# A change to a kernel

A Trainium2 kernel in Tile for eight cores. Each change is traced through the code before it is run; then its result is given, and at the end why.

## The inputs

From the reference program:

~~~python
D_MODEL = 1024
BATCH = 1
SEQ = 1024
DEPTH = 1
D_PLE = 256
RWKV_WIDTH = D_MODEL // 2
HEAD_SIZE = 64
N_HEADS = RWKV_WIDTH // HEAD_SIZE
POOL_WIDTH = D_MODEL - RWKV_WIDTH
POOL_WINDOWS = (2, 4, 8, 16)
N_POOL_GROUPS = len(POOL_WINDOWS)
POOL_GROUP = POOL_WIDTH // N_POOL_GROUPS
DECAY_LORA = 64
AAA_LORA = 64
GATE_LORA = 128
RWKV_SPLITS = (RWKV_WIDTH, 2 * RWKV_WIDTH, 3 * RWKV_WIDTH, 3 * RWKV_WIDTH + DECAY_LORA, 3 * RWKV_WIDTH + DECAY_LORA + AAA_LORA)
RWKV_IN = 3 * RWKV_WIDTH + DECAY_LORA + AAA_LORA + GATE_LORA
IN_WIDTH = RWKV_IN + POOL_WIDTH
D_FF = -(-8 * D_MODEL // (3 * 256)) * 256
ALPHA = (2.0 * DEPTH) ** 0.25
BETA = (8.0 * DEPTH) ** -0.25
LN_EPS = 1e-5
GN_EPS = 1e-5 * HEAD_SIZE
kernel_name = 'hybrid_rwkv7_pool_deepnorm'
~~~

The reference program's inputs, by name, type and shape, before any split over the cores:

~~~text
x: bfloat16 [1, 1024, 1024]
p: bfloat16 [1, 1, 1024, 256]
ln_in_g: bfloat16 [1024]
ln_in_b: bfloat16 [1024]
w_in: bfloat16 [1, 1024, 2304]
mu_shift: bfloat16 [1, 1792]
w0: bfloat16 [1, 512]
wl_up: bfloat16 [1, 64, 512]
a0: bfloat16 [1, 512]
al_up: bfloat16 [1, 64, 512]
gl_up: bfloat16 [1, 128, 512]
k_k: bfloat16 [1, 512]
k_a: bfloat16 [1, 512]
r_k: bfloat16 [1, 8, 64]
lnx_g: bfloat16 [1, 512]
lnx_b: bfloat16 [1, 512]
pool_w: bfloat16 [1, 4, 128, 128]
pool_scale: bfloat16 [1, 512]
w_out: bfloat16 [1, 1024, 1024]
ln1_g: bfloat16 [1, 1024]
ln1_b: bfloat16 [1, 1024]
ffn_gate: bfloat16 [1, 1024, 2816]
ffn_up: bfloat16 [1, 1024, 2816]
ffn_down: bfloat16 [1, 2816, 1024]
pl_proj: bfloat16 [1, 256, 1024]
pl_gate: bfloat16 [1, 1024, 1024]
ln2_g: bfloat16 [1, 1024]
ln2_b: bfloat16 [1, 1024]
~~~

## The kernel

This version passes the check below. Parts that the changes do not touch are left out, as marked.

~~~python
import ml_dtypes
import numpy as np
import concourse.bass as bass
from concourse import mybir
from concourse.kernels.custom_comms.mesh import tile_mesh_alltoall_device
from contextlib import ExitStack
AF = mybir.ActivationFunctionType
OP = mybir.AluOpType
BF = mybir.dt.bfloat16
F32 = mybir.dt.float32
ALL = ("core_a", "core_b", "hbm")
GROUPS = [list(range(8))]
CDEC = float(np.exp(-0.5))
ALPHA = float(2.0 ** 0.25)
# ... lines 15 to 18 left out
WIDE = ("ident", "rst", "up_s", "up_i", "cen", "ones")
HALF = ("id64", "us64", "u1", "l2", "l4", "l8", "l16", "l32")
def input_shard_spec():
    return {
# ... lines 23 to 28 left out
        "gl_up": (None, None, ALL),
# ... lines 30 to 32 left out
        "lnx_g": (None, ALL),
        "lnx_b": (None, ALL),
    }
def _tables():
# ... lines 37 to 43 left out
    rst = np.ones((128, 128), np.float32)
    rst[:, 0] = 0.0
    m = {"rst": rst, "us64": t > s, "id64": eye, "ident": eye, "up_s": t > s, "up_i": t >= s, "cen": eye - blk / 64.0, "ones": blk,
# ... lines 47 to 54 left out
    edge = np.zeros((8, 128, 2, 4, 16), np.float32)
    for g, w in enumerate((2, 4, 8, 16)):
        band[:, g] = ((s <= t) & (s > t - w)) / float(w) - eye
        for c in range(8):
            for o in range(16):
                pos = c * 128 + o
                cnt = min(pos + 1, w)
                for src in range(pos - cnt + 1, pos + 1):
# ... lines 63 to 69 stand in the diff
    nc = tc.nc
# ... lines 71 to 76 stand in the diff
    band_d = nc.inline_tensor(band.reshape(128, 512), name="tab_band")
    edge_d = nc.inline_tensor(edge, name="tab_edge")
    win = ins["w_in"][0]
    def cm(h, j):
        return (j // 2) * 4 + h * 2 + (j % 2)
    with ExitStack() as top:
        wp = top.enter_context(tc.sbuf_pool(name="wts", bufs=1))
        cp = top.enter_context(tc.sbuf_pool(name="cst", bufs=1))
        f1s, fas, fbs = ExitStack(), ExitStack(), ExitStack()
        fa = fas.enter_context(tc.sbuf_pool(name="fronta", bufs=1))
        f1 = f1s.enter_context(tc.sbuf_pool(name="front1", bufs=1))
        masks = cp.tile([128, NT], BF, name="masks")
        wz = cp.tile([128, 512], BF, name="wz")
# ... lines 90 to 93 left out
        def mk(n):
            if n in WIDE:
                o = WIDE.index(n) * 128
                return masks[:, o:o + 128]
            o = len(WIDE) * 128 + HALF.index(n) * 64
            return masks[:, o:o + 64]
        ident = mk("ident")
        A.preload_act_table_set("natural_log_exp_and_others")
        xo = f1.tile([128, 1024], BF, name="xo")
        SP.dma_start(out=xo[:, 0:512], in_=ins["x"][0, :, 0:512])
        A.dma_start(out=xo[:, 512:1024], in_=ins["x"][0, :, 512:1024])
        vrA = f1.tile([18, 128], BF, name="vrA")
        A.dma_start(out=vrA[0:8, :], in_=ins["ln_in_g"].rearrange("(k p) -> k p", p=128))
        A.dma_start(out=vrA[8:16, :], in_=ins["ln_in_b"].rearrange("(k p) -> k p", p=128))
        G.dma_start(out=masks[:, 0:256], in_=tab_d[:, 0:256])
        G.dma_start(out=masks[:, 256:NT], in_=tab_d[:, 256:NT])
        wsl = f1.tile([128, 8, 448], BF, name="wsl")
        winv = win.rearrange("(k p) c -> p k c", p=128)
        SP.dma_start(out=wsl[:, :, 0:256], in_=winv[:, :, 1536:1792])
        SP.dma_start(out=wsl[:, :, 256:320], in_=winv[:, :, bass.ds(pid * 64 + 512, 64)])
        SP.dma_start(out=wsl[:, :, 320:384], in_=winv[:, :, bass.ds(pid * 64, 64)])
        SP.dma_start(out=wsl[:, :, 384:448], in_=winv[:, :, bass.ds(pid * 64 + 1024, 64)])
        mub = f1.tile([128, 2, 64], BF, name="mub")
        for i_, o_ in ((0, 512), (1, 0)):
            SP.dma_start(out=mub[:, i_, :], in_=ins["mu_shift"][0:1, bass.ds(pid * 64 + o_, 64)].to_broadcast([128, 64]))
        wsh = f1.tile([128, 2, 8, 64], BF, name="wsh")
        vrB = f1.tile([10, 128], BF, name="vrB")
        vrC = f1.tile([20, 128], BF, name="vrC")
        def dup(r, n):
            return vrB[r:r + n, :].rearrange("j (h c) -> j h c", h=2)
        A.dma_start(out=vrA[16:18, :], in_=ins["mu_shift"][0, 1536:1792].rearrange("(j c) -> j c", j=2))
        for r, nm in ((2, "w0"), (3, "a0"), (4, "k_k")):
            G.dma_start(out=dup(r, 1), in_=ins[nm][0:1, :].unsqueeze(1).to_broadcast([1, 2, 64]))
        G.dma_start(out=dup(5, 1), in_=ins["k_a"][0:1, :].unsqueeze(1).to_broadcast([1, 2, 64]))
        G.dma_start(out=dup(6, 1), in_=ins["r_k"][0, 0:1, :].unsqueeze(1).to_broadcast([1, 2, 64]))
        for hh in range(2):
            SP.dma_start(out=vrB[7:10, hh * 64:hh * 64 + 64], in_=ins["mu_shift"][0, 0:1536].rearrange("(j c) -> j c", j=3)[:, bass.ds(pid * 64, 64)])
        SP.dma_start(out=vrB[0:2, :], in_=ins["mu_shift"][0, 1536:1792].rearrange("(j c) -> j c", j=2))
        SP.dma_start(out=vrC[0:4, :], in_=ins["pool_scale"][0].rearrange("(k p) -> k p", p=128))
        SP.dma_start(out=vrC[4:12, :], in_=ins["ln1_g"][0].rearrange("(k p) -> k p", p=128))
        SP.dma_start(out=vrC[12:20, :], in_=ins["ln1_b"][0].rearrange("(k p) -> k p", p=128))
        wal = cp.tile([128, 64], BF, name="wal")
# ... lines 136 to 150 stand in the diff
        der = cp.tile([128, 16], F32, name="der")
        ybT = cp.tile([128, 4, 128], BF, name="ybT")
        ycat = cp.tile([128, 8, 64], BF, name="ycat")
        ysend = cp.tile([128, 8, 64], BF, name="ysend")
        pin = cp.tile([128, 256], BF, name="pin")
        plp = cp.tile([128, 2, 1024], BF, name="plp")
        hTo = cp.tile([128, 8, 130], BF, name="hTo")
        G.memset(hTo[:, :, 0:2], 0.0)
        hTa = cp.tile([128, 8, 128], BF, name="hTa")
        zs = cp.tile([128, 3, 2, 256], BF, name="zs")
        lgg = cp.tile([128, 8, 64], BF, name="lgg")
        bvg = cp.tile([128, 8, 64], BF, name="bvg")
        epsg = cp.tile([128, 1], F32, name="epsg")
        V.memset(epsg[:], GN_EPS)
        epsl = cp.tile([128, 1], F32, name="epsl")
# ... lines 166 to 171 stand in the diff
            rs = pool.tile([128, 1], F32, name=tagp + "rs")
            nb = pool.tile([128, 1], F32, name=tagp + "nb")
            for q in range(2):
                V.bn_stats(out=st[:, q, :], in_=halves[q])
# ... lines 176 to 180 left out
        def transpose_affine(src, dst, vv, gi, bi, fine=False, o=0):
            tps = [bank([128, 4, 128], BF, "tps") for _ in range(2)]
            for k in (0, 1, 4, 5, 2, 3, 6, 7) if fine else range(8):
                PE.transpose(tps[k % 2][:, k // 2, :], src[:, k * 128:(k + 1) * 128], ident)
            for k in (0, 1, 4, 5, 2, 3, 6, 7) if fine else range(8):
                i = tps[k % 2][:, k // 2, :]
                if k % 2 == 0:
                    V.tensor_scalar(out=dst[:, k, o:o + 128], in0=i, scalar1=vv[:, gi + k:gi + k + 1], scalar2=vv[:, bi + k:bi + k + 1], op0=OP.mult, op1=OP.add)
                else:
                    A.activation(dst[:, k, o:o + 128], i, AF.Identity, bias=vv[:, bi + k:bi + k + 1], scale=vv[:, gi + k:gi + k + 1])
        hTe = [f1.tile([128, 8, 4, 130], BF, name="hTe%d" % i) for i in range(2)]
        lsend = f1.tile([128, 2, 130], BF, name="lsend")
        lg = fa.tile([128, 8, 2, 130], BF, name="lg")
        pm = top.enter_context(tc.psum_pool(name="pm", bufs=1))
        def bank(shape, dt=F32, nm="b"):
            return pm.tile(shape, dt, name=nm, tag="ps", bufs=6)
        def bank2(shape, dt=F32, nm="c"):
            return pm.tile(shape, dt, name=nm, tag="psq", bufs=2)
        UN = {"k": (256, 8), "r": (320, 7), "v": (384, 9)}
        zp = {n: bank([128, 2, 256], F32, "z" + n) for n in UN}
        ACTE, PEE, DVEE = mybir.EngineType.Activation, mybir.EngineType.PE, mybir.EngineType.DVE
        zwarm = zp["v"][:].rearrange("p a b -> p (a b)")
        with tc.manual_schedule(engines={ACTE, PEE}):
            rs0, nb0 = ln_stats([xo[:, 0:512], xo[:, 512:1024]], f1, "o")
            warm(9, zwarm)
            vps = bank2([128, 32], BF, "vps")
            PE.transpose(vps[:, 0:18], vrA[:], ident[0:18, 0:18])
            V.tensor_copy(out=vecA[:], in_=vps[:, 0:18])
            V.tensor_scalar(out=derl[:], in0=vecA[:, 16:18], scalar1=-1.0, scalar2=1.0, op0=OP.mult, op1=OP.add)
            xh = f1.tile([128, 1024], BF, name="xh")
            V.tensor_scalar(out=xh[:, 0:512], in0=xo[:, 0:512], scalar1=rs0[:], scalar2=nb0[:], op0=OP.mult, op1=OP.add)
            A.activation(xh[:, 512:1024], xo[:, 512:1024], AF.Identity, bias=nb0[:], scale=rs0[:])
            transpose_affine(xh, hTo, vecA, 0, 8, o=2)
            psl = [bank2([128, 128], F32, "psl") for _ in range(2)]
            for j in range(2):
                for k in range(8):
                    PE.matmul(psl[j][:], lhsT=wsl[:, k, j * 128:j * 128 + 128], rhs=hTo[:, k, 2:130], start=(k == 0), stop=(k == 7))
            t1l = f1.tile([128, 2, 128], F32, name="t1l")
            for j in range(2):
                A.activation(t1l[:, j, :], psl[j][:], AF.Identity, scale=derl[:, j:j + 1])
                V.scalar_tensor_tensor(out=lsend[:, j, 1:128], in0=psl[j][:, 0:127], scalar=vecA[:, 16 + j:17 + j], in1=t1l[:, j, 1:128], op0=OP.mult, op1=OP.add)
                V.tensor_scalar(out=lsend[:, j, 128:130], in0=psl[j][:, 126:128], scalar1=vecA[:, 16 + j:17 + j], scalar2=None, op0=OP.mult)
            A.copy(lsend[:, :, 0], t1l[:, :, 0])
            for i_, n in ((0, "k"), (1, "r")):
                wn = wsl[:, :, UN[n][0]:UN[n][0] + 64]
                V.tensor_tensor(out=wsh[:, i_], in0=wn, in1=mub[:, i_:i_ + 1, :].to_broadcast([128, 8, 64]), op=OP.mult)
                V.tensor_tensor(out=wn, in0=wn, in1=wsh[:, i_], op=OP.subtract)
# ... lines 228 to 235 stand in the diff
            i2 = cc.remote_dma_broadcast_einops(lg[:].rearrange("p r j t -> p r (j t)"), lsend[:].rearrange("p j t -> p (j t)"), remote_sem=s2_, repeat="R p f -> S p R f")
            i1 = cc.remote_dma_broadcast_einops(hTe[1][:].rearrange("p r k t -> p r (k t)"), hTo[:, 4:8, :].rearrange("p k t -> p (k t)"), remote_sem=s1, repeat="R p f -> S p R f")
            cc.wait_inc(s0, i0, acquire=[hTe[0][:]])
            cc.wait_inc(s2_, i2, acquire=[lg[:]])
            cc.wait_inc(s1, i1, acquire=[hTe[1][:]])
        wout = wp.tile([128, 8, 1024], BF, name="wout", offset=0)
        gate = [wp.tile([128, 8, 1408], BF, name="gate%d" % i, offset=16384 + i * 22528) for i in range(2)]
        up = [wp.tile([128, 8, 1408], BF, name="up0", offset=16384 + 45056)]
# ... lines 244 to 249 stand in the diff
        poolw = cp.tile([128, 4, 128], BF, name="poolw")
        G.tensor_copy(out=poolw[0:1, 0, 0:1], in_=seed)
        G.tensor_copy(out=pin[0:1, 0:1], in_=seed)
        G.tensor_copy(out=plp[0:1, 0, 0:1], in_=seed)
        SP.dma_start(out=wu[:], in_=winv[:, :, 1792:2304])
        def halo(piece):
            V.tensor_copy(out=hTe[piece][:, 1:8, :, 1], in_=hTe[piece][:, 0:7, :, 129])
        def zmm(n, piece):
            col = UN[n][0]
            taps = 1 if n == "v" else 2
            for tap in range(taps):
                for k in range(4):
                    kk_ = piece * 4 + k
                    lt = wsl[:, kk_, col:col + 64] if tap == 0 else wsh[:, 0 if n == "k" else 1, kk_, :]
                    for q in range(2):
                        for h in range(2):
                            c0 = q * 4 + h * 2
                            PE.matmul(zp[n][64 * h:64 * h + 64, q, :], lhsT=lt, rhs=hTe[piece][:, c0:c0 + 2, k, 2 - tap:130 - tap], start=(piece == 0 and tap == 0 and k == 0 and q == 0), stop=(piece == 1 and tap == taps - 1 and k == 3 and q == 1))
        E32 = ("thw", "cs", "nrm", "csm")
        def ta(shape, dt, nm):
            if nm in ("sq", "rn", "rk"):
                return fa.tile(shape, dt, name=nm, tag="e16", bufs=2)
            if nm in E32:
                return fa.tile(shape, dt, name=nm, tag="e32", bufs=4)
            return fa.tile(shape, dt, name=nm)
        twd = ta([64, 8, 128], BF, "twd")
        psw = bank([128, 2, 256], F32, "psw")
# ... lines 277 to 284 stand in the diff
        ek = ta([128, 4, 128], BF, "ek")
        sgd = ta([128, 8, 128], BF, "sgd")
        mid64 = ta([64, 9], F32, "mid64")
        f64 = ta([64, 8], F32, "f64")
        e64 = ta([64, 8], F32, "e64")
        ff = ta([128, 4], F32, "ff")
        G.memset(mid64[:, 8:9], 0.0)
        kk = ta([128, 512], BF, "kk")
        sq = ta([128, 512], BF, "sq")
        nrm = ta([128, 512], F32, "nrm")
        rn = ta([128, 512], BF, "rn")
        kkn = ta([128, 512], BF, "kkn")
        ane = ta([128, 512], BF, "ane")
        aq = ta([128, 4, 2, 128], BF, "aq")
        bn = ta([128, 4, 128], BF, "bn")
        k2 = ta([128, 512], BF, "k2")
        kt = ta([128, 4, 128], BF, "kt")
        rk = ta([128, 512], BF, "rk")
        rz = zs[:, 1].rearrange("p a b -> p (a b)")
# ... lines 304 to 308 left out
        def shift_b(n):
            vi = UN[n][1]
            ps = zp[n]
            t1s[n] = t1 = fa.tile([128, 2, 256], F32, name="t1", tag="t1", bufs=1)
            t2s[n] = t_ = fa.tile([128, 2, 256], BF, name="t2", tag="t2", bufs=1)
            G.memset(t_[0:64, 0, 0:1], 0.0)
            A.activation(t1[:], ps[:], AF.Identity, scale=der[:, vi:vi + 1])
            A.activation(t_[:, :, 1:256], ps[:, :, 0:255], AF.Identity, scale=vec[:, vi:vi + 1])
            A.activation(t_[64:128, :, 0], ps[0:64, :, 255], AF.Identity, scale=vec[0:64, vi:vi + 1])
            A.activation(t_[0:64, 1, 0:1], ps[64:128, 0, 255:256], AF.Identity, scale=vec[64:128, vi:vi + 1])
        R2 = (slice(0, 64), slice(64, 128))
        def half(n, k):
            return mk(n).unsqueeze(1).to_broadcast([128, k, 64])
        LTd = ta([128, 8, 64], BF, "LTd")
        LTo = ta([64, 8, 64], BF, "LTo")
        U = fa.tile([128, 8, 64], BF, name="U", tag="U", bufs=2)
        M = fa.tile([128, 8, 64], BF, name="M", tag="M", bufs=2)
        bks = {}
        def bscores(jp):
            bks[jp] = bk = [bank([128, 2, 128]) for _ in range(2)]
            for m in range(2):
                for h in range(2):
                    j = jp * 2 + m
                    hs = R2[h]
                    PE.matmul(bk[h][0:64, m, 0:128], lhsT=bn[hs, j, 0:64], rhs=aq[hs, j, 0, :], start=True, stop=True)
                    PE.matmul(bk[h][64:128, m, 0:64], lhsT=bn[hs, j, 64:128], rhs=aq[hs, j, 0, 64:128], start=True, stop=True)
        def bevac(jp):
# ... lines 336 to 340 left out
            V.tensor_tensor(out=LTd[:, gs, :], in0=LTd[:, gs, :], in1=half("id64", 4), op=OP.add)
            V.tensor_tensor(out=U[:, gs, :], in0=LTd[:, gs, :], in1=half("u1", 4), op=OP.mult)
            ps = bank2([128, 4, 64])
            for i in range(4):
                for r in R2:
                    PE.matmul(ps[r, i, :], lhsT=U[r, jp * 4 + i, :], rhs=mk("id64")[r, :], start=True, stop=True)
# ... lines 347 to 370 stand in the diff
            V.tensor_scalar(out=der[:, 5:6], in0=vec[:, 5:6], scalar1=-0.5, scalar2=1.0, op0=OP.mult, op1=OP.add)
            V.tensor_tensor(out=lg[:, 1:8, :, 0], in0=lg[:, 1:8, :, 0], in1=lg[:, 0:7, :, 129], op=OP.add)
            A.activation(twd[:], lg[0:64, :, 0, 0:128], AF.Tanh)
            for q in range(2):
# ... lines 375 to 378 left out
                for h in range(2):
                    c0 = q * 4 + h * 2
                    PE.matmul(psw[64 * h:64 * h + 64, q, :], lhsT=wal[0:64, :], rhs=twd[:, c0:c0 + 2, :], start=True, stop=True)
            A.activation(tha[:], psa[:].rearrange("p a b -> p (a b)"), AF.Tanh, bias=der[:, 3:4], scale=0.5)
# ... lines 383 to 392 stand in the diff
            kz = zp["k"][:].rearrange("p a b -> p (a b)")
            V.tensor_scalar(out=kk[:], in0=kz, scalar1=vec[:, 4:5], scalar2=None, op0=OP.mult)
# ... lines 395 to 403 stand in the diff
            QS = (slice(0, 256), slice(256, 512))
            for qs in QS:
                V.tensor_scalar(out=nrm[:, qs], in0=psn[:, qs], scalar1=1e-24, scalar2=None, op0=OP.max)
            for qs in QS:
# ... lines 408 to 412 left out
            V.tensor_tensor(out=e64[:], in0=e64[:], in1=mid64[:, 1:9], op=OP.add)
            V.tensor_tensor(out=c4(ane), in0=c4(ane), in1=ek[:], op=OP.mult)
            for q in range(2):
                qs = QS[q]
                js = slice(q * 2, q * 2 + 2)
# ... lines 418 to 433 stand in the diff
            for jp in range(2):
# ... lines 435 to 445 stand in the diff
            SP.dma_start(out=t[:], in_=ins[nm][0].unsqueeze(0).to_broadcast([128, 1024]))
# ... lines 447 to 456 stand in the diff
        w_load(up, uv, 1)
        SP.dma_start(out=pin[:], in_=ins["p"][0, 0])
        SP.dma_start(out=plp[:], in_=ins["pl_proj"][0].rearrange("(k p) c -> p k c", p=128))
        f1s.close()
        f2 = fbs.enter_context(tc.sbuf_pool(name="frontb", bufs=1, reuse_waits="tile"))
# ... lines 462 to 468 left out
        vcen = t2([128, 8, 64], BF, "vcen")
        ktok = t2([128, 8, 64], BF, "ktok")
        btok = t2([128, 8, 64], BF, "btok")
        ga = t2([128, 8, 2, 64], BF, "ga")
# ... lines 473 to 475 left out
        kh = ta([128, 4, 128], BF, "kh")
        bh = ta([128, 4, 128], BF, "bh")
        up_s = mk("up_s").unsqueeze(1)
        up_i = mk("up_i").unsqueeze(1)
        G.memset(U6[64:128, :, 0:64], 0.0)
        G.memset(ones[:], 1.0)
        dF = fa.tile([64, 8, 64], F32, name="dF", tag="e32", bufs=4)
        G.tensor_tensor(out=dF[:], in0=ident[0:64, 0:64].unsqueeze(1).to_broadcast([64, 8, 64]), in1=f64[:].unsqueeze(2).to_broadcast([64, 8, 64]), op=OP.mult)
        def level(M, U, b, f1_, f2_, f3_, fpe):
            last = b == 32
            X = fa.tile([128, 8, 64], BF, name="X", tag="X", bufs=2)
            M2 = fa.tile([128, 8, 64], BF, name="M2", tag="M", bufs=2)
            U2 = U6 if last else fa.tile([128, 8, 64], BF, name="U2", tag="U", bufs=2)
            for g in range(2):
                gs = slice(g * 4, g * 4 + 4)
                ps = bank([128, 4, 64])
                for i in range(4):
                    for r in R2:
                        PE.matmul(ps[r, i, :], lhsT=LTd[r, g * 4 + i, :], rhs=M[r, g * 4 + i, :], start=True, stop=True)
                V.tensor_tensor(out=X[:, gs, :], in0=ps[:], in1=half("l%d" % b, 4), op=OP.mult)
            fpe()
            f1_()
            for g in range(2):
                gs = slice(g * 4, g * 4 + 4)
                ps = bank([128, 4, 64])
                for i in range(4):
                    for r in R2[:1] if last else R2:
                        PE.matmul(ps[r, i, :], lhsT=U[r, g * 4 + i, :], rhs=X[r, g * 4 + i, :], start=True, stop=True)
                if last:
                    A.copy(M2[0:64, gs, :], ps[0:64])
                else:
                    A.copy(M2[:, gs, :], ps[:])
                ps = bank([128, 4, 64])
                for i in range(4):
                    for r in R2:
                        PE.matmul(ps[r, i, :], lhsT=X[r, g * 4 + i, :], rhs=U[r, g * 4 + i, :], start=True, stop=True)
                cpy = (lambda o, i: V.tensor_copy(out=o, in_=i)) if g == 0 else A.copy
                if last:
                    for r in R2:
                        cpy(U2[r, gs, r], ps[r])
                else:
                    cpy(U2[:, gs, :], ps[:])
                if g == 0:
                    f2_()
            f3_()
            return M2, U2
        def none():
            pass
        kb = {}
        def kscores(jp, h):
            kb[jp, h] = bk = bank2([128, 2, 256])
            for m in range(2):
                j = jp * 2 + m
                PE.matmul(bk[:, m, :], lhsT=kt[R2[h], j, :], rhs=aq[R2[h], j, :, :].rearrange("p a b -> p (a b)"), start=True, stop=True)
        def amask(jp, h):
            c0 = cm(h, jp * 2)
            V.tensor_tensor(out=AkT[:, c0:c0 + 2, :], in0=kb[jp, h][:, :, 0:128], in1=up_s.to_broadcast([128, 2, 128]), op=OP.mult)
        def qmask(jp, h):
            c0 = cm(h, jp * 2)
            A.copy(QkT[:, c0:c0 + 2, :], kb[jp, h][:, :, 128:256])
            G.tensor_tensor(out=QkT[:, c0:c0 + 2, :], in0=QkT[:, c0:c0 + 2, :], in1=up_i.to_broadcast([128, 2, 128]), op=OP.mult)
        qb = {}
        def qscores(jp, h):
            qb[jp, h] = bk = bank2([128, 2, 128])
            for m in range(2):
                j = jp * 2 + m
                PE.matmul(bk[:, m, :], lhsT=bn[R2[h], j, :], rhs=aq[R2[h], j, 1, :], start=True, stop=True)
        def bmask(jp, h):
            c0 = cm(h, jp * 2)
            V.tensor_tensor(out=QbT[:, c0:c0 + 2, :], in0=qb[jp, h][:], in1=up_i.to_broadcast([128, 2, 128]), op=OP.mult)
        def totok(src, dst, cen=False):
            ps = bank([128, 4, 128], F32 if cen else BF, "tk")
            for j in range(4):
                if cen:
                    PE.matmul(ps[:, j, :], lhsT=src[:, j, :], rhs=mk("cen"), start=True, stop=True)
                else:
                    PE.transpose(ps[:, j, :], src[:, j, :], ident)
            for q in range(2):
                A.copy(dst[:, q * 4:q * 4 + 4, :].rearrange("p (h m) c -> p m h c", h=2), ps[:, 2 * q:2 * q + 2, :].rearrange("p m (h c) -> p m h c", h=2))
        vz4 = vz.rearrange("p (a b) -> p a b", a=4)
        def gatep():
            psg = bank([128, 8, 64])
            for c in range(8):
                PE.matmul(psg[:, c, :], lhsT=sgd[:, c, :], rhs=glt[:], start=True, stop=True)
            A.copy(gtok[:], psg[:])
        def bonus():
            for h in range(2):
                psb = bank([128, 8])
                for j in range(4):
                    c = cm(h, j)
                    PE.matmul(psb[:, c:c + 1], lhsT=rk[R2[h], j * 128:(j + 1) * 128], rhs=ones[R2[h], :], start=True, stop=True)
                A.copy(bon[:].rearrange("p (q h m) -> p q h m", q=2, h=2)[:, :, h], psb[:].rearrange("p (q h m) -> p q h m", q=2, h=2)[:, :, h])
        top.enter_context(tc.manual_schedule(engines={ACTE, PEE, DVEE}))
        if True:
# ... lines 570 to 588 stand in the diff
                PE.matmul(ps[64:128, c, :], lhsT=LTo[:, c, :], rhs=M[0:64, c, :], start=True, stop=True)
            psA = bank([128, 8, 64])
            for c in range(8):
                PE.matmul(psA[:, c, :], lhsT=AkT[:, c, :], rhs=vcen[:, c, :], start=True, stop=True)
            V.tensor_copy(out=X[64:128, 0:4, :], in_=ps[64:128, 0:4, :])
            A.copy(X[64:128, 4:8, :], ps[64:128, 4:8, :])
            qscores(1, 1)
# ... lines 596 to 601 stand in the diff
            totok(kh[:], ktok[:])
            V.tensor_copy(out=U[0:64, 0:4, 64:128], in_=ps[0:64, 0:4, :])
            A.copy(U[0:64, 4:8, 64:128], ps[0:64, 4:8, :])
            bmask(1, 1)
            ua = t2([128, 8, 2, 64], BF, "ua")
            for g in range(2):
                ps = bank([128, 4, 128])
                for i in range(4):
                    c = g * 4 + i
                    PE.matmul(ps[:, i, :], lhsT=U[:, c, :], rhs=ga[:, c].rearrange("p a b -> p (a b)"), start=True, stop=True)
                (V.tensor_copy if g == 0 else A.copy)(ua[:, g * 4:g * 4 + 4].rearrange("p c a b -> p c (a b)"), ps[:])
            psp = bank([64, 8, 64])
            for c in range(8):
                PE.matmul(psp[:, c, :], lhsT=ua[:, c, 1, :], rhs=btok[:, c, :], start=True, stop=True)
            PT = t2([64, 8, 64], BF, "PT")
            V.tensor_tensor(out=PT[:], in0=psp[:], in1=dF[:], op=OP.add)
            psQ = bank([64, 8, 64])
            for c in range(7):
# ... lines 620 to 626 stand in the diff
                ps = bank([64, 4, 128])
                for i in range(4):
                    h, j = i // 2, q * 2 + i % 2
                    PE.matmul(ps[:, i, :], lhsT=ua[:, q * 4 + i, 1, :], rhs=QbT[:, q * 4 + i, :], start=True, stop=False)
                    PE.matmul(ps[:, i, :], lhsT=ident[:, R2[h]], rhs=aq[:, j, 1, :], start=False, stop=True)
                A.copy(QhT[:, q * 4:q * 4 + 4, :], ps[:])
            ssq = t2([128, 8], F32, "ssq")
            ysq = fa.tile([128, 8, 64], F32, name="ysq", tag="e32", bufs=4)
            yc = fa.tile([128, 8, 64], BF, name="yc", tag="e16", bufs=2)
            G.tensor_tensor(out=bvg[:], in0=vtok[:], in1=bon[:].unsqueeze(2).to_broadcast([128, 8, 64]), op=OP.mult)
            G.tensor_tensor(out=bvg[:], in0=bvg[:], in1=lbx[:].unsqueeze(1).to_broadcast([128, 8, 64]), op=OP.add)
            G.tensor_tensor(out=bvg[:], in0=bvg[:], in1=gtok[:], op=OP.mult)
            def gn(lo, hi, pso):
                n = hi - lo
                c_ = slice(lo, hi)
                def a1():
                    if n == 1:
                        A.activation(ysq[:, lo, :], pso[:, 0, :], AF.Square, accum_out=ssq[:, lo:hi])
                    else:
                        A.activation(ysq[:, c_], pso[:], AF.Square)
                        V.tensor_reduce(out=ssq[:, c_], in_=ysq[:, c_], axis=mybir.AxisListType.X, op=OP.add)
                    A.activation(ssq[:, c_], ssq[:, c_], AF.Ln, bias=epsg[:], scale=1.0 / 64)
                    A.activation(ssq[:, c_], ssq[:, c_], AF.Exp, scale=-0.5)
                def a2():
                    if n == 1:
                        V.scalar_tensor_tensor(out=yc[:, lo, :], in0=pso[:, 0, :], scalar=ssq[:, lo:hi], in1=lgg[:, lo, :], op0=OP.mult, op1=OP.mult)
                    else:
                        V.tensor_tensor(out=yc[:, c_], in0=pso[:], in1=ssq[:, c_].unsqueeze(2).to_broadcast([128, n, 64]), op=OP.mult)
                def a3():
                    if n > 1:
                        V.tensor_tensor(out=yc[:, c_], in0=yc[:, c_], in1=lgg[:, c_], op=OP.mult)
                    V.tensor_tensor(out=ysend[:, c_], in0=yc[:, c_], in1=bvg[:, c_], op=OP.add)
# ... lines 659 to 661 left out
            A.copy(qst[:, 1:7], psQ[:, 1:7, :])
# ... lines 663 to 665 left out
            def opart(c):
                for lo, hi in ((0, 4), (4, 7), (7, 8)):
                    if c == lo:
                        pso = bank([128, hi - lo, 64])
# ... lines 670 to 672 left out
                PE.matmul(pso[:, c - lo, :], lhsT=QkT[:, c, :], rhs=vcen[:, c, :], start=True, stop=False)
# ... lines 674 to 676 left out
            for c in range(1, 8):
                if c < 7:
                    psq = bank2([64, 64], F32, "psq")
                    PE.matmul(psq[:], lhsT=PT[:, c, :], rhs=S[:], start=True, stop=True)
                    Sn = f2.tile([64, 64], BF, name="S", tag="S", bufs=3)
                    V.tensor_tensor(out=Sn[:], in0=psq[:], in1=qst[:, c, :], op=OP.add)
# ... lines 683 to 695 left out
            psd = bank([128, 4, 128])
            for g in range(4):
                PE.matmul(psd[:, g, :], lhsT=uT[:, 0, g * 128:g * 128 + 128], rhs=bandt[:, g, :], start=(g == 0), stop=False)
            for g in range(4):
                PE.matmul(psd[:, g, 0:16], lhsT=uT[:, 1, g * 128:g * 128 + 128], rhs=edget[:, 1, g, :], start=False, stop=(g == 3))
            for f in todo:
                f()
            A.copy(dT[:], psd[:])
            psy = bank([128, 4, 128])
            for g in range(4):
# ... lines 706 to 712 stand in the diff
        up.append(wp.tile([128, 8, 1408], BF, name="up1", offset=16384 + 67584))
        G.tensor_copy(out=gate[1][0:1, 0, :].rearrange("p (q c) -> p q c", q=2)[:, :, 0], in_=ycat[0:1, 0, 0:2])
        G.tensor_copy(out=up[1][0:1, 0, :].rearrange("p (q c) -> p q c", q=2)[:, :, 0], in_=ycat[0:1, 0, 0:2])
        with tc.sbuf_pool(name="back", bufs=1, reuse_waits="tile") as bp:
# ... lines 717 to 724 left out
            if True:
                mix = [bank([128, 512], F32, "mixp") for _ in range(2)]
                for k in range(8):
                    PE.matmul(mix[k // 4][:, (k % 4) * 128:(k % 4) * 128 + 128], lhsT=hTa[:, k, :], rhs=ident, start=(k % 4 == 0), stop=False)
# ... lines 729 to 731 left out
                pps = bank2([128, 2, 128], BF, "ppT")
                for k in range(2):
                    PE.transpose(pps[:, k, :], pin[:, k * 128:(k + 1) * 128], ident)
                pT = bp.tile([128, 2, 128], BF, name="pT")
                A.copy(pT[:], pps[:])
                warm(4, bank2([128, 512], F32, "wps")[:])
                yps = bank([128, 4, 128], BF, "yps")
                for k in range(4):
                    PE.transpose(yps[:, k, :], ycat[:, 2 * k:2 * k + 2, :].rearrange("p a b -> p (a b)"), ident)
                yaT = bp.tile([128, 4, 128], BF, name="yaT")
                V.tensor_copy(out=yaT[:, 0:2], in_=yps[:, 0:2])
                A.copy(yaT[:, 2:4], yps[:, 2:4])
# ... lines 744 to 747 left out
                SP.dma_start(out=plg[:], in_=ins["pl_gate"][0].rearrange("(k p) c -> p k c", p=128))
                G.tensor_copy(out=down[0:1, 0, :].rearrange("p (q c) -> p q c", q=2)[:, :, 0], in_=ycat[0:1, 0, 0:2])
                G.tensor_copy(out=down[0:1, 0, 896:897], in_=ycat[0:1, 0, 0:1])
                dv = ins["ffn_down"][0].rearrange("(k p) c -> p k c", p=128)
                cuts = ((0, 512), (512, 896), (896, 1024))
                for lo, hi in cuts:
                    SP.dma_start(out=down[:, :, lo:hi], in_=dv[:, :, lo:hi])
                rs1, nb1 = ln_stats([mix[0][:], mix[1][:]], bp, "l1")
                x1 = bp.tile([128, 1024], BF, name="x1", tag="x1", bufs=1)
                for q in range(2):
                    V.tensor_scalar(out=x1[:, q * 256:q * 256 + 256], in0=mix[0][:, q * 256:q * 256 + 256], scalar1=rs1[:], scalar2=nb1[:], op0=OP.mult, op1=OP.add)
# ... lines 759 to 828 left out
~~~

## The check

Each version is built for the chip and then run in the instruction-level simulator with its race detector on. The run must end, and the outputs must be finite and agree with the reference within bounds. A version can fail by a data race, a semaphore race, a deadlock, NaN or inf, wrong values, a read of memory that it has not written, or a refusal by the build. The simulator fills memory that was never written with NaN and refuses most reads of bytes that still belong to an earlier tile. Tile gives a tile its slot at its first write; tiles of one tag take their slots in the order in which the code first writes them, while other ready work may be reordered; a deadlock over slots is found when the kernel is built.

## Change 1, to the kernel above

~~~diff
--- before.py
+++ after.py
@@ -63,7 +63,8 @@
                     if src >= c * 128:
                         edge[c, src - c * 128, 0, g, o] += 1.0 / cnt
                     else:
-                        edge[c, (c - 1) * 16 + src - (c - 1) * 128 - 112, 1, g, o] += 1.0 / cnt
+                        for j in range(4):
+                            edge[c, 32 * j + src - (c - 1) * 128 - 112, 1, g, o] += 1.0 / cnt
                 edge[c, o, 0, g, o] -= 1.0
     return tab.astype(bf), band.astype(bf), edge.reshape(8 * 128, 128).astype(bf)
 def kernel(tc, ins, outs):
@@ -71,6 +72,8 @@
     out = outs[0]
     V, A, G, PE, SP = nc.vector, nc.scalar, nc.gpsimd, nc.tensor, nc.sync
     pid = nc.sync.partition_id()
+    gpid = nc.gpsimd.partition_id()
+    prev = (gpid + 7) % 8
     tab, band, edge = _tables()
     NT = tab.shape[1]
     tab_d = nc.inline_tensor(tab, name="tab_masks")
@@ -136,15 +139,10 @@
         A.dma_start(out=wal[0:64, :], in_=ins["wl_up"][0])
         A.dma_start(out=wal[64:128, :], in_=ins["al_up"][0])
         glt = cp.tile([128, 64], BF, name="glt")
-        SP.dma_start(out=glt[:], in_=ins["gl_up"][0])
         lgx = cp.tile([128, 64], BF, name="lgx")
         lbx = cp.tile([128, 64], BF, name="lbx")
-        SP.dma_start(out=lgx[:], in_=ins["lnx_g"][0:1, :].to_broadcast([128, 64]))
-        SP.dma_start(out=lbx[:], in_=ins["lnx_b"][0:1, :].to_broadcast([128, 64]))
         bandt = cp.tile([128, 4, 128], BF, name="bandt")
         edget = cp.tile([128, 2, 4, 16], BF, name="edget")
-        SP.dma_start(out=bandt[:].rearrange("p g t -> p (g t)"), in_=band_d[:, :])
-        SP.dma_start(out=edget[:].rearrange("p a g t -> p (a g t)"), in_=edge_d[bass.ds(pid * 128, 128), :])
         vecA = cp.tile([128, 18], F32, name="vecA")
         derl = cp.tile([128, 2], F32, name="derl")
         vec = cp.tile([128, 30], F32, name="vec")
@@ -166,6 +164,8 @@
         V.memset(epsl[:], LN_EPS)
         ln15 = cp.tile([128, 1], F32, name="ln15")
         V.memset(ln15[:], 15.0 * float(np.log(2.0)))
+        rst = fa.tile([128, 4, 128], BF, name="rst")
+        G.tensor_copy(out=rst[:], in_=mk("rst").unsqueeze(1).to_broadcast([128, 4, 128]))
         def ln_stats(halves, pool, tagp):
             st = pool.tile([128, 2, 6], F32, name=tagp + "st")
             mv = pool.tile([128, 2], F32, name=tagp + "mv")
@@ -228,8 +228,7 @@
             A.preload_act_table_set("exp_and_others")
             warm(4, zwarm)
         PLE = mybir.EngineType.Pool
-        pool_order = ExitStack()
-        pool_order.enter_context(tc.manual_schedule(engines={PLE}))
+        top.enter_context(tc.manual_schedule(engines={PLE}))
         with tc.collective(replica_groups=GROUPS, shared_outs=[hTe[0][:], hTe[1][:], lg[:]], sems=3) as cc:
             s0, s1, s2_ = cc.sems
             i0 = cc.remote_dma_broadcast_einops(hTe[0][:].rearrange("p r k t -> p r (k t)"), hTo[:, 0:4, :].rearrange("p k t -> p (k t)"), remote_sem=s0, repeat="R p f -> S p R f")
@@ -244,6 +243,9 @@
         wu = wp.tile([128, 8, 512], BF, name="wu", offset=16384 + 67584)
         seed = hTe[1][0:1, 0, 0, 2:3]
         G.tensor_copy(out=wu[0:1, 0, 0:1], in_=seed)
+        hTl = cp.tile([128, 8, 16], BF, name="hTl")
+        for i in range(2):
+            G.tensor_copy(out=hTl[:, i * 4:i * 4 + 4, :], in_=hTe[i][:, bass.ds(prev, 1), :, 114:130].rearrange("p r k t -> p (r k) t"))
         G.tensor_copy(out=wout[0:1, 0, 0:1], in_=seed)
         G.tensor_copy(out=gate[0][0:1, 0, :].rearrange("p (q c) -> p q c", q=2)[:, :, 0], in_=hTe[1][0:1, 0, 0, 2:4])
         G.tensor_copy(out=up[0][0:1, 0, :].rearrange("p (q c) -> p q c", q=2)[:, :, 0], in_=hTe[1][0:1, 0, 0, 2:4])
@@ -277,8 +279,6 @@
         psa = bank([128, 2, 256], F32, "psa")
         thw = ta([128, 512], F32, "thw")
         tha = ta([128, 512], BF, "tha")
-        rst = ta([128, 4, 128], BF, "rst")
-        G.tensor_copy(out=rst[:], in_=mk("rst").unsqueeze(1).to_broadcast([128, 4, 128]))
         cs = ta([128, 4, 128], F32, "cs")
         csm = ta([128, 4, 128], F32, "csm")
         eqx = ta([128, 4, 130], BF, "eqx")
@@ -347,24 +347,26 @@
             A.copy(M[:, gs, :], ps[:])
         uT = cp.tile([128, 2, 512], BF, name="uT")
         ups = {}
-        def umm(w, ks):
+        def umm(ks):
             if 0 in ks:
-                ups[w] = bank([128, 512], F32, "ups")
+                ups[0] = bank([128, 512], F32, "ups")
             for k in ks:
-                lt = hTo[:, k, 2:130] if w == 0 else hTl[:, k, :]
-                PE.matmul(ups[w][:], lhsT=lt, rhs=wu[:, k, :], start=(k == 0), stop=(k == 7))
-        pool_order.close()
-        hTl = cp.tile([128, 8, 128], BF, name="hTl")
-        for i in range(2):
-            G.tensor_copy(out=hTl[:, i * 4:i * 4 + 4, :].rearrange("p k (r t) -> p k r t", r=8), in_=hTe[i][:, :, :, 114:130].rearrange("p r k t -> p k r t"))
+                PE.matmul(ups[0][:], lhsT=hTo[:, k, 2:130], rhs=wu[:, k, :], start=(k == 0), stop=(k == 7))
+        def uhalo():
+            ups[1] = bank([128, 512], F32, "uph")
+            for a in range(2):
+                for j in range(4):
+                    PE.matmul(ups[1][32 * j:32 * j + 16, :], lhsT=hTl[:, 2 * j + a, :], rhs=wu[:, 2 * j + a, :], start=(a == 0), stop=(a == 1), tile_position=(0, 32 * j))
+        G.memset(uT[:, 1, :], 0.0)
         with tc.manual_schedule(engines={ACTE, PEE, DVEE}):
+            def vrows(r_, n_, o_):
+                vps = bank2([128, 32], BF, "vps2")
+                PE.transpose(vps[:, 0:n_], r_[:], ident[0:n_, 0:n_])
+                V.tensor_copy(out=vec[:, o_:o_ + n_], in_=vps[:, 0:n_])
+            vrows(vrB, 10, 0)
             halo(0)
             zmm("k", 0)
             zmm("r", 0)
-            for r_, n_, o_ in ((vrB, 10, 0), (vrC, 20, 10)):
-                vps = bank2([128, 32], BF, "vps2")
-                PE.transpose(vps[:, 0:n_], r_[:], ident[0:n_, 0:n_])
-                V.tensor_copy(out=vec[:, o_:o_ + n_], in_=vps[:, 0:n_])
             V.tensor_scalar(out=der[:, 0:10], in0=vec[:, 0:10], scalar1=-1.0, scalar2=1.0, op0=OP.mult, op1=OP.add)
             V.tensor_scalar(out=der[:, 2:4], in0=vec[:, 2:4], scalar1=0.5, scalar2=None, op0=OP.mult)
             V.tensor_scalar(out=der[:, 4:5], in0=vec[:, 5:6], scalar1=0.5, scalar2=None, op0=OP.mult)
@@ -383,10 +385,9 @@
             A.activation(thw[:], psw[:].rearrange("p a b -> p (a b)"), AF.Tanh, bias=der[:, 2:3], scale=0.5)
             A.activation(sgd[:], lg[:, :, 1, 0:128], AF.Tanh, scale=0.5)
             A.preload_act_table_set("natural_log_exp_and_others")
-            zmm("v", 0)
             halo(1)
             zmm("k", 1)
-            zmm("r", 1)
+            zmm("v", 0)
             V.tensor_scalar(out=thw[:], in0=thw[:], scalar1=0.5, scalar2=0.5, op0=OP.mult, op1=OP.add)
             V.tensor_tensor_scan(out=cs[:].rearrange("p a b -> p (a b)"), data0=rst[:].rearrange("p a b -> p (a b)"), data1=thw[:], initial=0.0, op0=OP.mult, op1=OP.add)
             V.tensor_scalar(out=ane[:], in0=tha[:], scalar1=-0.5, scalar2=-0.5, op0=OP.mult, op1=OP.add)
@@ -395,9 +396,10 @@
             V.tensor_tensor(out=sq[:], in0=kk[:], in1=kk[:], op=OP.mult)
             psn = bank2([128, 512], F32, "psn")
             PE.matmul(psn[:], lhsT=mk("ones"), rhs=sq[:], start=True, stop=True)
+            zmm("r", 1)
             zmm("v", 1)
-            umm(0, range(8))
             G.tensor_tensor(out=csm[:], in0=cs[:], in1=cs[:, :, 63:64].to_broadcast([128, 4, 128]), op=OP.subtract)
+            G.tensor_scalar(out=sgd[:], in0=sgd[:], scalar1=0.5, scalar2=0.5, op0=OP.mult, op1=OP.add)
             A.activation(eqx[:, :, 0], cs[:, :, 63], AF.Exp, scale=CDEC)
             A.activation(ek[:], csm[:], AF.Exp, scale=CDEC)
             A.activation(eqx[:, :, 1:129], csm[:], AF.Exp, scale=-CDEC)
@@ -418,16 +420,15 @@
                 V.tensor_tensor(out=kkn[:, qs], in0=kk[:, qs], in1=rn[:, qs], op=OP.mult)
                 V.tensor_tensor(out=aq[:, js, 0, :], in0=c4(kkn)[:, js], in1=eqx[:, js, 0:128], op=OP.mult)
                 V.tensor_tensor(out=bn[:, js], in0=c4(kkn)[:, js], in1=c4(ane)[:, js], op=OP.mult)
-            A.copy(uT[:, 0, :], ups[0][:])
             A.copy(rz, zp["r"][:].rearrange("p a b -> p (a b)"))
             A.activation(f64[:], e64[:], AF.Exp, scale=-CDEC)
             bscores(0)
             bscores(1)
-            umm(1, (0, 1))
+            umm((0, 1))
             for h in range(2):
                 A.copy(ff[64 * h:64 * h + 64, :].rearrange("p (q m) -> p q m", q=2), f64[:].rearrange("p (q h m) -> p q h m", q=2, h=2)[:, :, h, :])
             bevac(0)
-            umm(1, (2,))
+            umm((2,))
             bevac(1)
             V.tensor_scalar(out=k2[:], in0=tha[:], scalar1=der[:, 4:5], scalar2=der[:, 5:6], op0=OP.mult, op1=OP.add)
             V.tensor_tensor(out=k2[:], in0=k2[:], in1=kz, op=OP.mult)
@@ -435,11 +436,11 @@
                 for h in range(2):
                     c0 = cm(h, jp * 2)
                     A.copy(LTo[:, c0:c0 + 2, :], bks[jp][h][0:64, :, 64:128])
+        G.tensor_tensor(out=aq[:, :, 1, :], in0=rz.rearrange("p (a b) -> p a b", a=4), in1=eqx[:, :, 1:129], op=OP.mult)
         G.tensor_tensor(out=kt[:], in0=c4(k2), in1=ek[:], op=OP.mult)
         def shift_g(n):
             u = list(UN).index(n)
             G.tensor_tensor(out=zs[:, u], in0=t1s[n][:], in1=t2s[n][:], op=OP.add)
-        G.tensor_tensor(out=aq[:, :, 1, :], in0=rz.rearrange("p (a b) -> p a b", a=4), in1=eqx[:, :, 1:129], op=OP.mult)
         bc = {}
         def bc_load(nm, pool, **kw):
             t = pool.tile([128, 1024], BF, name="bc_" + nm, **kw)
@@ -447,10 +448,20 @@
             bc[nm] = t
         gv = ins["ffn_gate"][0].rearrange("(k p) c -> p k c", p=128)
         uv = ins["ffn_up"][0].rearrange("(k p) c -> p k c", p=128)
+        G.tensor_copy(out=glt[0:1, 0:1], in_=seed)
+        G.tensor_copy(out=lgx[0:1, 0:1], in_=seed)
+        G.tensor_copy(out=lbx[0:1, 0:1], in_=seed)
+        G.tensor_copy(out=bandt[0:1, 0, 0:1], in_=seed)
+        G.tensor_copy(out=edget[0:1, 0, 0, 0:1], in_=seed)
         def w_load(wt, src, q):
             SP.dma_start(out=wt[q // 2][:, :, (q % 2) * 704:(q % 2) * 704 + 704], in_=src[:, :, q * 704:q * 704 + 704])
         SP.dma_start(out=poolw[:], in_=ins["pool_w"][0].rearrange("g c d -> c g d"))
         SP.dma_start(out=wout[:], in_=ins["w_out"][0].rearrange("(k p) c -> p k c", p=128))
+        SP.dma_start(out=glt[:], in_=ins["gl_up"][0])
+        SP.dma_start(out=lgx[:], in_=ins["lnx_g"][0:1, :].to_broadcast([128, 64]))
+        SP.dma_start(out=lbx[:], in_=ins["lnx_b"][0:1, :].to_broadcast([128, 64]))
+        SP.dma_start(out=bandt[:].rearrange("p g t -> p (g t)"), in_=band_d[:, :])
+        SP.dma_start(out=edget[:].rearrange("p a g t -> p (a g t)"), in_=edge_d[bass.ds(pid * 128, 128), :])
         w_load(gate, gv, 0)
         w_load(up, uv, 0)
         w_load(gate, gv, 1)
@@ -570,19 +581,18 @@
             def vshift():
                 shift_b("v")
                 shift_g("v")
-            M, U = level(M, U, 2, none, none, vshift, lambda: (totok(aq[:, :, 0, :], ga[:, :, 1, :]), umm(1, (3, 4))))
+            M, U = level(M, U, 2, none, none, vshift, lambda: (totok(aq[:, :, 0, :], ga[:, :, 1, :]), umm((3,))))
             G.tensor_copy(out=bandt[:, :, 0:16], in_=edget[:, 0])
-            G.tensor_scalar(out=sgd[:], in0=sgd[:], scalar1=0.5, scalar2=0.5, op0=OP.mult, op1=OP.add)
             for j in range(4):
                 G.tensor_scalar(out=bh[:, j, :], in0=bn[:, j, :], scalar1=ff[:, j:j + 1], scalar2=None, op0=OP.mult)
             for j in range(4):
                 G.tensor_scalar(out=kh[:, j, :], in0=kt[:, j, :], scalar1=ff[:, j:j + 1], scalar2=None, op0=OP.mult)
             G.tensor_scalar(out=rk[:], in0=rz, scalar1=vec[:, 6:7], scalar2=None, op0=OP.mult)
             G.tensor_tensor(out=rk[:], in0=rk[:], in1=k2[:], op=OP.mult)
-            M, U = level(M, U, 4, none, lambda: amask(0, 0), lambda: qmask(0, 0), lambda: (kscores(0, 0), umm(1, (5,))))
-            M, U = level(M, U, 8, none, lambda: (amask(0, 1), bmask(0, 0)), lambda: (qmask(0, 1), gatep()), lambda: (kscores(0, 1), qscores(0, 0), umm(1, (6,))))
-            M, U = level(M, U, 16, none, lambda: (amask(1, 0), bmask(0, 1)), lambda: (qmask(1, 0), totok(vz4, vcen[:], True), A.copy(uT[:, 1, :], ups[1][:])), lambda: (kscores(1, 0), qscores(0, 1), umm(1, (7,))))
-            M, U = level(M, U, 32, none, lambda: (amask(1, 1), bmask(1, 0)), lambda: (qmask(1, 1), totok(bh[:], btok[:]), bonus()), lambda: (kscores(1, 1), qscores(1, 0)))
+            M, U = level(M, U, 4, none, lambda: amask(0, 0), lambda: qmask(0, 0), lambda: (kscores(0, 0), umm((4,))))
+            M, U = level(M, U, 8, none, lambda: (amask(0, 1), bmask(0, 0)), lambda: (qmask(0, 1), gatep()), lambda: (kscores(0, 1), qscores(0, 0), umm((5,))))
+            M, U = level(M, U, 16, none, lambda: (amask(1, 0), bmask(0, 1)), lambda: (qmask(1, 0), totok(vz4, vcen[:], True)), lambda: (kscores(1, 0), qscores(0, 1), umm((6,))))
+            M, U = level(M, U, 32, none, lambda: (amask(1, 1), bmask(1, 0)), lambda: (qmask(1, 1), totok(bh[:], btok[:]), bonus()), lambda: (kscores(1, 1), qscores(1, 0), umm((7,))))
             X = fa.tile([128, 8, 64], BF, name="X6", tag="X", bufs=2)
             ps = bank([128, 8, 64])
             for c in range(8):
@@ -596,6 +606,7 @@
             ps = bank([128, 8, 64])
             for c in range(8):
                 PE.matmul(ps[0:64, c, :], lhsT=X[64:128, c, :], rhs=U[64:128, c, 64:128], start=True, stop=True)
+            uhalo()
             V.tensor_copy(out=ga[:, 0:4, 0, :], in_=psA[:, 0:4, :])
             A.copy(ga[:, 4:8, 0, :], psA[:, 4:8, :])
             totok(vz4, vtok[:])
@@ -620,7 +631,12 @@
                 PE.matmul(psQ[:, c, :], lhsT=ktok[:, c, :], rhs=vcen[:, c, :], start=(c == 0), stop=False)
                 PE.matmul(psQ[:, c, :], lhsT=btok[:, c, :], rhs=ua[:, c, 0, :], start=False, stop=(c == 6))
             qst = t2([64, 8, 64], F32, "qst")
+            G.tensor_scalar(out=hTa[:], in0=hTo[:, :, 2:130], scalar1=ALPHA, scalar2=None, op0=OP.mult)
             G.tensor_tensor(out=lgg[:], in0=gtok[:], in1=lgx[:].unsqueeze(1).to_broadcast([128, 8, 64]), op=OP.mult)
+            A.copy(uT[:, 0, :], ups[0][:])
+            for j in range(4):
+                A.copy(uT[32 * j:32 * j + 16, 1, :], ups[1][32 * j:32 * j + 16, :])
+            vrows(vrC, 20, 10)
             QhT = t2([64, 8, 128], BF, "QhT")
             dT = t2([128, 4, 128], BF, "dT")
             def qhat(q, eng):
@@ -706,7 +722,6 @@
                 PE.matmul(psy[:, g, :], lhsT=poolw[:, g, :], rhs=dT[:, g, :], start=True, stop=True)
             for g in range(4):
                 A.activation(ybT[:, g, :], psy[:, g, :], AF.Identity, scale=vec[:, 10 + g:11 + g])
-        G.tensor_scalar(out=hTa[:], in0=hTo[:, :, 2:130], scalar1=ALPHA, scalar2=None, op0=OP.mult)
         tile_mesh_alltoall_device(tc, ycat[:], ysend[:], replica_groups=GROUPS)
         fbs.close()
         fas.close()
~~~

### Trace

1. Hunks in order.
 - edge: halo rows are replicated at 32j + r, j = 0..3.
 - `gpid`, `prev`: a Pool register expression.
 - Loads of glt, lgx, lbx, bandt and edget leave the early SP queue.
 - `rst` moves up within `fa`.
 - The Pool manual schedule lasts until `top` closes, not until `pool_order.close()`.
 - `hTl` shrinks to [128,8,16], from rank `prev` only.
 - `umm` keeps only the own-rank product; `uhalo` is new (bank "uph", tag "ps"); `uT[:,1]` gets a memset.
 - `vrows` replaces the loop over vrB and vrC: vrB first, vrC much later.
 - zmm order changes; the sgd scaling and the aq second half move earlier.
 - Seeds and late DMAs are added for the five constants.
 - Levels take one `umm` step each; `uhalo()` follows level 32.
 - hTa, the uT copies and `vrows(vrC, 20, 10)` come after psQ.

2. Does the edge table agree with uhalo? A halo source has src from c*128-15 to c*128-1, so src-(c-1)*128-112 runs 1..15, and rows 32j+1..32j+15 carry 1/cnt. `uhalo` gives quadrant j the sum over k = 2j and 2j+1; j=0 takes 0,1 and j=3 takes 6,7. The K=128 matmul `lhsT=uT[:, 1, ...]` with `rhs=edget[:, 1, g, :]` adds the four partial sums, so all eight k enter once. Rows 32j+16..32j+31 of uT are zero by `G.memset(uT[:, 1, :], 0.0)`. Core 0 takes prev = 7, and its halo table is all zero. The values are equal but for rounding.

3. Do the start flags in "uph" clear each other? The order is a=0 for j=0..3 with start, then a=1 without. Each j writes 16 partitions from 32j, one quadrant each. The Trainium skill's PSUM page makes the zero region one bank by the quadrants written, so the four groups are independent. Column tiles at 0/32/64/96 match `tile_position=(0, 32 * j)`. The ACT copies read only the 16 written rows of each quadrant.

4. hTl: `hTe[i][:, bass.ds(prev, 1), :, 114:130]` has strides r = 520, k = 130, so "(r k) t" merges to [128,4,16]. Column 114 holds token 112 because hTo starts at 2. `halo` writes column 1 only, so no overlap arises. The copy precedes both uses, and Tile tracks it against the collective through `cc.wait_inc(... acquire=...)`.

5. Do "ps" slots run out with six? At `umm((0, 1))` zp k and zp v are live, and four `bks`; zp r is freed by `A.copy(rz, ...)`, psw and psa by the two Tanh reads. ups[0] would be the seventh. A release that does not need a later PE instruction is required. The printed DVE work of bevac(0) and bevac(1) reads LTd; then `V.tensor_tensor(out=k2[:], in0=k2[:], in1=kz, ...)` frees zp k. None of those printed lines waits for PE work behind umm (lines 336 to 340 are left out, but untouched). So umm stalls and then proceeds. ups[0] is then held to `A.copy(uT[:, 0, :], ups[0][:])`.

6. Near uhalo: ups[0], the X6 bank, psA, the second inverse bank and uph make five; totok is the sixth. The X6 bank is freed by the X copies that stand earlier, and psA by the ga copies just before totok(vtok). The following totok(kh) has a free slot. uph lasts until its four copies after psQ, leaving four slots to rotate through psum tiles that are each copied in turn. No cycle shows.

7. Pool in program order: `G.tensor_copy(out=bandt[:, :, 0:16], in_=edget[:, 0])` waits for SP DMAs that depend only on seeds issued earlier on Pool. dF takes a fifth e32 slot once thw is released, after the scan and before any later Pool step. vshift's memset, ACT shift and Pool add are in a consistent order. sgd scaling precedes gatep. hTa precedes its readers. The second half of aq precedes kscores.

8. Moved rows: `der[:, 0:10]` reads vec[:, 0:10], written by `vrows(vrB, 10, 0)` first. Columns 10..29 are first needed at `scale=vec[:, 10 + g:11 + g]`, after `vrows(vrC, 20, 10)`. The destination is in order. What of the source?

9. `vrC = f1.tile([20, 128], BF, name="vrC")` lives in f1, and its declaration is not altered. The old loop read it before `f1s.close()`. The new call stands after `qst` and `lgg`, long after `f1s.close()` and `f2 = fbs.enter_context(tc.sbuf_pool(name="frontb", ..., reuse_waits="tile"))`. Thus f1's bytes are handed to f2 while one reader of vrC is still to come. `seed`, also in f1, was checked: its new uses for glt to edget stand before the close. vrB is read early. vrC is the only one late.

10. Do f2 tiles cover vrC? In f1, before vrC stand xo 2048, vrA 256, wsl 7168, mub 256, wsh 2048 and vrB 256 bytes, so vrC lies near byte 12032 if placed in code order. f2's printed tiles alone are vcen, ktok, btok 1024 each, ga 2048, ua 2048, PT 1024, qst 2048, QhT 2048, dT 1024: 13312 bytes, and lines 462 to 468 and 473 to 475 hide more (AkT, QkT, QbT, U6 appear to be among them). If f2 starts where f1 did, vrC's bytes go to some f2 tile; with the hidden ones counted it is likely one written early, such as ga or a neighbour. The exact one is not printed.

11. What follows from the overlap? A tile's release depends on all of its accessors, so vrC is released only after `PE.transpose(vps[:, 0:n_], r_[:], ...)` of the late call. The f2 tile over it must wait for that release before its first write. PE, ACT and DVE are in manual order: level 2's `totok(aq[:, :, 0, :], ga[:, :, 1, :])`, the vcen, AkT and U6 products and psQ all stand ahead of the vrC transpose on PE. PE waits for data in an f2 tile, that tile waits for vrC's release, and the release waits for PE to reach the transpose. That is a closed cycle, found when the slots are assigned. If the release were instead placed at the close, the transpose would read bytes owned by an f2 tile, which is a read of another tile's data.

12. Weighing: the halo arithmetic, banks, Pool order and new loads close. The standing fault is vrC read after its pool closed. By the release rule it shows first as a slot deadlock in the build; a stale-tile read is the second possibility, and a pass would need f2 to miss vrC's 256 bytes before the transpose. The forecast is a deadlock.

Verdict before the run: it deadlocks (chance of passing: 13 in 100).

### Result

The version deadlocked.

~~~text
concourse.bass_interp.DeadlockException: Deadlock detected!
Tile plg_1359 (needed by I-1360, InstDMACopy from kernel.py::763) is waiting for a slot of tag 'offset=0 bytes=16384 bufs=1 align_bytes=32' of pool 'wts' (bufs=1); all of that tag's slots are held by wout_279.
Tile bc_ln2_g_1821 (needed by I-1822, InstDMACopy from kernel.py::447) is waiting for a slot of tag 'offset=32768 bytes=2048 bufs=1 align_bytes=32' of pool 'wts' (bufs=1); live tiles on the bytes of that tag's free slots: gate0_280.
Tile bc_ln2_b_1823 (needed by I-1824, InstDMACopy from kernel.py::447) is waiting for a slot of tag 'offset=34816 bytes=2048 bufs=1 align_bytes=32' of pool 'wts' (bufs=1); live tiles on the bytes of that tag's free slots: gate0_280.
If the tiles on a line above must be live at the same time, raise bufs= for their tag or give some of them another tag.
If tiles on the same bytes must be live at the same time, give one of them other bytes, for example with offset= or a larger ring window.
Core 0, ins I-626, BassTilePoolBoundary (release boundary of pool front1) from kernel.py::471 deadlocked waiting for instruction I-1170, InstMatmult from kernel.py::364 to complete in instruction I-626
Core 0, ins I-626, BassTilePoolBoundary (release boundary of pool front1) from kernel.py::471 deadlocked waiting for instruction I-1941, BassTileRelease from test.py::544 to start in instruction I-626
Core 0, ins I-627, BassTilePoolBoundary (alloc boundary of pool frontb) from kernel.py::472 deadlocked waiting for instruction I-626, BassTilePoolBoundary (release boundary of pool front1) from kernel.py::471 to start in instruction I-627
Core 0, ins I-644, InstMemset from kernel.py::491 deadlocked waiting for instruction I-627, BassTilePoolBoundary (alloc boundary of pool frontb) from kernel.py::472 to complete in instruction I-644
[cut]
~~~

## Trying a fix

Steps 9 and 11 found it: I-1170, line 364, is the transpose in `vrows`, called late on vrC. I-626, front1's release at line 471, waits for it; frontb's boundary I-627 and I-644, the U6 memset at 491, wait behind. vrC needs a pool that outlives front1.

~~~diff
--- before.py
+++ after.py
@@ -122,5 +122,5 @@
         wsh = f1.tile([128, 2, 8, 64], BF, name="wsh")
         vrB = f1.tile([10, 128], BF, name="vrB")
-        vrC = f1.tile([20, 128], BF, name="vrC")
+        vrC = cp.tile([20, 128], BF, name="vrC")
         def dup(r, n):
             return vrB[r:r + n, :].rearrange("j (h c) -> j h c", h=2)
~~~

With vrC in `cp`, front1 has no reader after `f1s.close()`; the `seed` uses all precede it, so I-626 can complete and U6 can be written. The tile adds 256 bytes per partition, while `hTl` shrank from 2048 to 256, so space holds. The waits on wout and gate0 look like consequences. The main risk is a hidden second fault from the Pool order, now manual through the back part with its left-out lines. Chance of passing: 82 in 100.

The patched version passed the check.

The pass confirms that vrC's late read held the build and that the waits on wout and gate0 were consequences; the Pool order raised no second fault. The patched version was not run on a chip. The patch cures the fault for the check: the tile now outlives its reader. It keeps the whole change, and gives up 256 bytes per partition of `cp` for the whole kernel. The printed code shows no other front1 tile read after the close.

## Why change 1 failed

The rule comes from the message: the alloc boundary of the next pool, if that pool lies on the closed pool's bytes, waits for the closed pool's release boundary, and that one waits for the late reader of a tile of the closed pool. The printed message is cut before the cycle closes; the rest of it, from U6 through the PE order to the transpose of vrC, is read from the code. A reader that stands after the close, behind work in a manually ordered engine that needs a new pool on the closed pool's bytes, therefore closes a cycle. Before the change the loop over `(vrB, 10, 0), (vrC, 20, 10)` read vrC ahead of `f1s.close()`, so the same declaration was harmless.

On a chip. The build stops while the instructions are being ordered, so no program exists and nothing reaches a chip.

The trace in hindsight. Step 9 decided it. Step 11's cycle through PE order is right in substance, but "The f2 tile over it must wait" is not what the message shows: the waits are between pool boundaries, and it mentions no overlap. Steps 10 and 12 therefore rested on a guess about bytes and left-out lines.

Step 7 "a fifth e32 slot": bufs=4, so dF is the fifth tile, in a reused slot. Step 10 "f2's printed tiles alone": with ssq (32) and three S slots (384) the sum is 13728 unpadded, not 13312.

The patched version keeps the Pool order of step 7 and the banks of steps 5 and 6, and its pass settles the doubts about both. In the first version front1's release waited for the late transpose, so the stale read that step 12 held as a second possibility could not arise; the patched version has no such late read.

To carry over. When a change moves a read later, compare the new place with the close of the pool that holds the source tile. If the reader stands after the close, check whether it also waits, through its data or behind other work in a manually ordered engine, for work that needs tiles of the pool opened next.
